# A change to a kernel

A Trainium2 kernel in Tile. Each change is traced through the code before it is run; then its result is given, and at the end why.

## The inputs

From the reference program:

~~~python
D_MODEL = 2048
BATCH = 1
SEQ = 512
DEPTH = 1
DEC_BATCH = 8
DEC_SEQ = 16
PAST_LEN = 512
CHUNK = 64
Q_BLOCK = 128
FOX_HEADS = 8
FOX_HEAD_DIM = 128
FOX_WIDTH = FOX_HEADS * FOX_HEAD_DIM
GDN_HEADS = 8
GDN_DK = 128
GDN_DV = 128
GDN_KEY_WIDTH = GDN_HEADS * GDN_DK
GDN_VAL_WIDTH = GDN_HEADS * GDN_DV
GDN_CONV_CH = 2 * GDN_KEY_WIDTH + GDN_VAL_WIDTH
CONV_W = 4
PLE_DIM = 256
LN_EPS = 1e-5
RMS_EPS = 1e-6
FOX_SCALE = FOX_HEAD_DIM ** -0.5
GDN_SCALE = GDN_DK ** -0.5
DEEPNORM_ALPHA = (2 * DEPTH) ** 0.25
DEEPNORM_BETA = (8 * DEPTH) ** -0.25
SEGMENTS = (FOX_WIDTH, FOX_WIDTH, FOX_WIDTH, FOX_HEADS, FOX_WIDTH,
            GDN_CONV_CH, GDN_HEADS, GDN_HEADS, GDN_VAL_WIDTH,
            D_MODEL, D_MODEL)
SPLIT_IDX = tuple(int(i) for i in np.cumsum(SEGMENTS)[:-1])
N_IN = int(sum(SEGMENTS))
kernel_name = 'fox_gdn_parallel_streaming_encoder'
~~~

The reference program's inputs, by name, type and shape:

~~~text
x_prompt: float32 [1, 512, 2048]
x_sample: float32 [8, 16, 2048]
cache_fox_k: float32 [1, 8, 512, 8, 128]
cache_fox_v: float32 [1, 8, 512, 8, 128]
cache_fox_logf: float32 [1, 8, 512, 8]
state_gdn_conv: float32 [1, 8, 3, 3072]
state_gdn: float32 [1, 8, 8, 128, 128]
p_prompt: float32 [1, 1, 512, 256]
p_sample: float32 [1, 8, 16, 256]
w_in: float32 [1, 2048, 12312]
fox_f_bias: float32 [1, 8]
gdn_conv_w: float32 [1, 4, 3072]
gdn_a_log: float32 [1, 8]
gdn_dt_bias: float32 [1, 8]
gdn_norm_w: float32 [1, 128]
w_out_fox: float32 [1, 1024, 2048]
w_out_gdn: float32 [1, 1024, 2048]
w_out: float32 [1, 2048, 2048]
ln_g: float32 [1, 2048]
ln_b: float32 [1, 2048]
w_pl_proj: float32 [1, 256, 2048]
w_pl_gate: float32 [1, 2048, 2048]
pl_norm_w: float32 [1, 2048]
~~~

## The kernel

This version passes the check below. Parts that the changes do not touch are left out, as marked.

~~~python
from collections import deque
from contextlib import ExitStack
import numpy as np
import concourse.bass as bass
import concourse.tile as tile
from concourse import mybir
F32 = mybir.dt.float32
F32R = mybir.dt.float32r
BF16 = mybir.dt.bfloat16
I32 = mybir.dt.int32
AF = mybir.ActivationFunctionType
ALU = mybir.AluOpType
AX = mybir.AxisListType
P = 128
DM = 2048
T = 640
NPT = 512
HALF = 320
H = 8
# ... lines 20 to 38 left out
class Kernel:
# ... lines 40 to 104 left out
    def until(self, cond):
        while not cond():
            self.clock += 0.88
            self.tick()
    def par(self, *gens):
        live = [[g, 0, 0.0] for g in gens]
# ... lines 111 to 126 left out
    def dps(self):
        return self.ps2.tile([P, 512], F32, tag="d", name="s", bufs=1)
    def banks_free(self):
        return not self.paced or all(self.read.get(x, 0.0) <= self.clock for x in self.banks[-self.nbanks:][:2])
    def zt(self, shape, tag, bufs=1, name=None):
        return self.zp.tile(shape, F32, tag=tag, name=name or tag, bufs=bufs)
# ... lines 133 to 194 left out
    def w_new(self, tag):
        pool = self.wp if tag == "wr" else self.zp
        return pool.tile([P, 1024], F32, tag=tag, name=tag, bufs=3)
# ... lines 198 to 202 left out
    def w_dma(self, half, lo=0, hi=1024):
# ... lines 204 to 248 left out
    def w_piece(self):
# ... lines 250 to 254 left out
        hi = self.wp.tile([P, 512], F32R, tag="wh", name="wh", bufs=self.PIECES)
        lo = self.wp.tile([P, 512], F32R, tag="wl", name="wl", bufs=self.PIECES)
# ... lines 257 to 272 left out
        hi, lo = self.wq[c, k // 4]
        s = slice((k % 4) * P, (k % 4) * P + P)
        return hi[:, s], lo[:, s]
    def split(self, src):
        nc = self.nc
        hi = self.xp.tile([P, T + 2], F32R, tag="xh", name="xh", bufs=KT)[:, 0:T]
        lo = self.xp.tile([P, T + 2], F32R, tag="xl", name="xl", bufs=KT)[:, 0:T]
# ... lines 280 to 282 left out
    def split_scaled(self, src, g, pair):
        nc = self.nc
        hi = self.xp.tile([P, T + 2], F32R, tag="xh", name="xh", bufs=KT)
        lo = self.xp.tile([P, T + 2], F32R, tag="xl", name="xl", bufs=KT)
# ... lines 287 to 324 left out
    def wide(self, banks, fin, after=None):
# ... lines 326 to 345 left out
    def pair(self, xf, fin, each=None, uv=None, half=False):
# ... lines 347 to 351 left out
        def run(i, form, bank, more=False):
# ... lines 353 to 356 left out
            for k in range(last + 1):
# ... lines 358 to 360 left out
                if half and ((c, i), 0) not in self.wq:
                    self.until(lambda: (self.w_ahead(), ((c, i), 0) in self.wq)[1])
# ... lines 363 to 502 left out
    def load_kv(self, h, what, j):
        store, t = (self.kc, "kc") if what == "k" else (self.vc, "vc")
# ... lines 505 to 507 left out
    def load_v(self, h):
        self.vn[h] = self.zt([P, 5, P], "vn", 2)
        self.nc.sync.dma_start(out=self.vn[h], in_=self.vd[:, :, h * P:(h + 1) * P].rearrange("t p d -> p t d"))
# ... lines 511 to 527 left out
    def fox(self, h, q, k):
# ... lines 529 to 531 left out
        sg = self.zt([P, T], "sg", 2)
        nc.sync.dma_start(out=sg, in_=self.sgf[h])
# ... lines 534 to 541 left out
        def parts(x, n, tag):
            hi = self.zp.tile([P, n], F32R, tag=tag + "h", name=tag + "h", bufs=1)
            lo = self.zp.tile([P, n], F32R, tag=tag + "l", name=tag + "l", bufs=1)
# ... lines 545 to 552 left out
        yield from self.par(self.fox_dec(h, q, k), self.fox_pro(h, q, k, qp, kp, sg))
    def fox_dec(self, h, q, k):
# ... lines 555 to 559 left out
        for par in range(2):
            for j in range(4):
                kc = self.kc[h, 2 * par + j // 2]
                nc.tensor.matmul(s1[32 * j:32 * j + 32, :], self.qpad[:, 2 * j + par, :],
                                 kc[:, (j % 2) * NPT:(j % 2 + 1) * NPT], start=(par == 0), stop=(par == 1))
# ... lines 565 to 572 left out
        self.qkdone[1] = h
# ... lines 574 to 591 left out
        while self.qkdone[0] < h:
# ... lines 593 to 595 left out
        vn = self.vn[h]
        od = self.dps()
        nc.tensor.matmul(od[:, 0:P], pn, vn[:, 4, :], start=True, stop=False, skip_group_check=True)
# ... lines 599 to 605 left out
        self.on = self.zt([P, P], "sq", 1, "on")
# ... lines 607 to 612 left out
    def fox_out(self, h, sg, og):
# ... lines 614 to 616 left out
        nc.vector.tensor_tensor(out=og[:, NPT:T], in0=pt[:, 0:P], in1=sg[:, NPT:T], op=ALU.mult)
        nc.sync.dma_start(out=self.ogd[h], in_=og)
        self.outdone = h
        yield 2
    def fox_pro(self, h, q, k, qp, kp, sg):
# ... lines 622 to 638 left out
        def output(i):
            vn = self.vn[h]
            ops = self.sps()
            for kb in range(i + 1):
                nc.tensor.matmul(ops[:, 0:P], vn[:, kb, :], pT[:, kb * P:(kb + 1) * P],
                                 start=(kb == 0), stop=(kb == i))
            sl = slice(i * P, (i + 1) * P)
            nc.vector.tensor_tensor(out=og[:, sl], in0=ops[:, 0:P], in1=sg[:, sl], op=ALU.mult)
# ... lines 647 to 654 left out
        def rest():
# ... lines 656 to 660 left out
            self.ends["gens"].append(self.fox_out(h, sg, og))
        for i in range(4):
            if i:
                if i == 2:
                    while self.outdone < h - 1:
# ... lines 666 to 672 left out
            if i == 2:
                self.qkdone[0] = h
# ... lines 675 to 685 left out
    def scale_e(self, re):
        nc = self.nc
        tags, e = [("kt", 2), ("vr", 2), ("lt", 2), ("qk", 2)], {}
# ... lines 689 to 743 left out
    def gdn(self, h, kq, v):
# ... lines 745 to 803 left out
        qk = self.zt([P, 5, P], "qk", 2)
        for t0 in (0, 2, 4):
# ... lines 806 to 812 left out
            for t in range(t0, min(t0 + 2, 5)):
# ... lines 814 to 816 left out
                nc.vector.scalar_tensor_tensor(out=qk[:, t, :], in0=pp[:, o + P:o + 256], scalar=rk[:, t:t + 1],
# ... lines 818 to 821 left out
        self.blocks["gens"].append(self.gdn_blocks(h, kq, lt, qk, gr, kt, vr, cs))
    def gdn_blocks(self, h, kq, lt, qk, qg, kt, vr, cs):
# ... lines 824 to 855 left out
        self.chunks["gens"].append(self.gdn_chunks(h, kq, lt, qk, qg, kt, vr, cs, u0, st))
    def gdn_chunks(self, h, kq, lt, qk, qg, kt, vr, cs, u0, st):
# ... lines 858 to 866 left out
        yield from self.par(self.gdn_pro(h, kq, lt, qk, qg, kt, vr, cs, u0),
                            self.gdn_dec(h, qk, kt, vr, cs, st))
        self.chdone = h
        self.ends["gens"].append(self.gdn_out(h, self.ob, cs))
    def gdn_out(self, h, ob, cs):
        nc = self.nc
        sg = self.zt([P, T], "og")
        nc.sync.dma_start(out=sg, in_=self.sgd[h])
# ... lines 875 to 889 left out
        og = sg
# ... lines 891 to 893 left out
        nc.vector.scalar_tensor_tensor(out=og[:, 0:NPT], in0=po, scalar=self.nw, in1=sg[:, 0:NPT],
# ... lines 895 to 897 left out
        nc.vector.scalar_tensor_tensor(out=og[:, NPT:T], in0=po[:, 0:P], scalar=self.nw, in1=sg[:, NPT:T],
# ... lines 899 to 906 left out
    def gdn_dec(self, h, qk, kt, vr, cs, st):
# ... lines 908 to 921 left out
        vn = self.zt([P, P], "vnd")
        nc.scalar.mul(vn, pd[:, 0:P], cs[:, 2, 4:5])
        vm = self.zt([P, 2, P], "vm")
        nc.gpsimd.tensor_tensor(out=vm, in0=vn[:, None, :].to_broadcast([P, 2, P]),
# ... lines 926 to 932 left out
        nc.tensor.matmul(pd[:, 0:P], qk[:, 4, :], vn, start=False, stop=True, skip_group_check=True)
# ... lines 934 to 948 left out
    def gdn_pro(self, h, kq, lt, qk, qg, kt, vr, cs, u0):
# ... lines 950 to 993 left out
        for t in range(4):
# ... lines 995 to 1008 left out
            vn = self.zt([P, P], "sq", 4, "vn")
            nc.scalar.mul(vn, pd[:, 0:P], cs[:, 2, t:t + 1])
            yield 2
            pd = self.sps()
            nc.tensor.matmul(pd[:, 0:P], kt[:, t, :], vn, start=True, stop=True)
# ... lines 1014 to 1022 left out
            nc.tensor.matmul(po[:, 0:P], qk[:, t, :], vn, start=(s is None), stop=True)
# ... lines 1024 to 1030 left out
    def run(self, ctx):
# ... lines 1032 to 1034 left out
        self.cst = ctx.enter_context(tc.tile_pool(name="cst", bufs=1))
        self.xp = ctx.enter_context(tc.tile_pool(name="xp", bufs=KT))
        self.wp = ctx.enter_context(tc.tile_pool(name="wp", bufs=2))
        self.ps = ctx.enter_context(tc.tile_pool(name="ps", bufs=4, space=bass.MemoryType.PSUM))
# ... lines 1039 to 1051 left out
        self.kc, self.vc, self.bias = {}, {}, {}
# ... lines 1053 to 1060 left out
        with tc.manual_schedule():
            with tc.tile_pool(name="ps2f", bufs=3, space=bass.MemoryType.PSUM) as self.ps2:
                with tc.tile_pool(name="zs", bufs=1) as self.zp:
                    self.front(work)
                with tc.tile_pool(name="zf", bufs=1) as self.zp:
                    self.phase_fox(work)
            with tc.tile_pool(name="ps2g", bufs=4, space=bass.MemoryType.PSUM) as self.ps2, \
                    tc.tile_pool(name="cs2", bufs=1) as c2, tc.tile_pool(name="zg", bufs=1) as self.zp:
# ... lines 1069 to 1073 left out
            with tc.tile_pool(name="ps2b", bufs=4, space=bass.MemoryType.PSUM) as self.ps2, \
                    tc.tile_pool(name="zb", bufs=1) as self.zp:
                self.tail()
    def values(self, g, temp, after=None):
# ... lines 1078 to 1088 left out
    def front(self, work):
        nc = self.nc
        raws = {}
        def tf(name):
            return self.zp.tile([P, T], F32, tag="tf", name=name, bufs=28)
# ... lines 1094 to 1107 left out
        wu = self.ps2.tile([P, 512], F32, tag="d", name="wu", bufs=1)
# ... lines 1109 to 1153 left out
        def sums(k):
# ... lines 1155 to 1161 left out
            t1 = self.zp.tile([P, 2, HALF], F32R, tag="tf", name="t1", bufs=28)
            th = self.zp.tile([P, T], F32R, tag="tf", name="th", bufs=28)
            tl = self.zp.tile([P, T], F32R, tag="tf", name="tl", bufs=28)
# ... lines 1165 to 1178 left out
        def gates(x, hf, z, u=None):
# ... lines 1180 to 1184 left out
            def close(n=self.ng + x):
                self.until(lambda: not work["gens"])
# ... lines 1187 to 1201 left out
                    pt = self.sps()[:, 0:len(ts) * P]
                    for j, t in enumerate(ts):
                        nc.tensor.transpose(pt[:, j * P:(j + 1) * P], m[x][:, t * P:(t + 1) * P], self.ident)
                    nc.scalar.copy(out=th[:, ts[0] * P:(ts[-1] + 1) * P], in_=pt)
                for d in (self.vd, self.o["fv"]):
                    nc.sync.dma_start(out=d[:, :, h * P:(h + 1) * P].rearrange("t p d -> p t d"),
                                      in_=th.rearrange("p (t d) -> p t d", d=P))
            if (x, hf) == (1, 0):
                soon.append(close)
            elif (x, hf) == (0, 1):
                late.append(close)
        def merges(x, hf, z, u=None):
            o = m[x][:, hf * HALF:(hf + 1) * HALF]
            if u is not None:
                nc.vector.tensor_tensor(out=o, in0=u, in1=z, op=ALU.add)
                z = o
            def close(n=self.nm + x):
                nc.scalar.activation(o, z, AF.Tanh, scale=0.5)
                if u is not None:
                    nc.sync.dma_start(out=self.md[n], in_=m[x])
            if (x, hf) == (0, 1):
                late.append(close)
            else:
                close()
        def heads(x, hf, z, u=None):
            o = m[x][:, hf * HALF:(hf + 1) * HALF]
            if u is not None:
                nc.vector.tensor_tensor(out=o, in0=u, in1=z, op=ALU.add)
            elif x:
                nc.scalar.copy(out=o, in_=z)
            else:
                nc.scalar.mul(o, z, FOX_SCALE)
            def close(h=self.APART[n - 6 - self.FRONT // 2]):
                if x == 0:
                    nc.scalar.mul(o, o, FOX_SCALE)
                nc.sync.dma_start(out=self.qkd[h, x], in_=m[x])
                if x:
                    nc.sync.dma_start(out=self.o["fk"][h], in_=m[x])
            if u is not None:
                late.append(close)
        self.ng = 0
        def weights():
            while work["gens"]:
                yield 1
            ws = self.zt([P, T], "nb", 1, "ws"), self.spare[1]
            yield from self.weight_sums([t[:, x:x + 256] for t in ws for x in (0, 256)], slice(0, 10), (6, 4, 2))
        self.sums["gens"].append(weights())
        for n in range(self.PAIRS):
            last = n == self.PAIRS - 1
            tiles = []
            def back(i, k):
                if (i, k) in ((0, 4), (1, 0)):
                    q = late if i else soon
                    while q:
                        q.popleft()()
                if not last:
                    return
                if i == 5 and k == 0:
                    for j in range(8):
                        if j % 3 == 0:
                            tiles.append(self.zt([P, 1024], "sr", 3, "xq"))
                        nc.sync.dma_start(out=tiles[-1][:, (j % 3) * HALF:(j % 3 + 1) * HALF],
                                          in_=self.i["xT"][2 * j][:, xb])
                if i == 6:
                    hi, lo = self.op[2 * k]
                    parts(tiles[k // 3][:, (k % 3) * HALF:(k % 3 + 1) * HALF], hi[:, xb], lo[:, xb])
            self.pair(xf, gates if n < 4 else vals if n < 6 else merges if n < 6 + self.FRONT // 2 else heads, back)
            if n < 4:
                self.ng += 2
            elif 6 <= n < 6 + self.FRONT // 2:
                self.nm += 2
        while late:
            late.popleft()()
        self.until(lambda: not self.sums["gens"])
    def phase_fox(self, work):
        nc = self.nc
        self.qpad = self.zt([P, 8, 32], "qpad")
        self.ppad = self.zt([P, 4, 8, 32], "ppad")
        nc.gpsimd.memset(self.qpad, 0.0)
        nc.gpsimd.memset(self.ppad, 0.0)
# ... lines 1282 to 1287 stand in the diff
        ws = self.zt([P, 1024], "ws")
        self.sums["gens"].append(self.weight_sums([ws[:, x:x + 256] for x in range(0, 1024, 256)], slice(10, 12),
                                                  (9, 7, 5, 20)))
        for h in range(H):
            qk = []
            if h in self.BETWEEN:
                self.mcol("eacc")
            for c in range(2):
# ... lines 1296 to 1303 stand in the diff
                    continue
                for hf in range(2):
                    sl = slice(hf * HALF, (hf + 1) * HALF)
                    if c == 0:
                        nc.scalar.mul(x[:, sl], acc[hf], FOX_SCALE)
                    else:
                        nc.scalar.copy(out=x[:, sl], in_=acc[hf])
                if c:
                    nc.sync.dma_start(out=self.o["fk"][h], in_=x)
            work["gens"].append(head(h, *qk))
        for _ in range(2 - len(self.BETWEEN)):
# ... lines 1315 to 1326 stand in the diff
                op.append((hi, lo))
        self.mcol("eacc", after=after)
        self.proj(0, op)
        self.proj(1, op)
        self.until(lambda: not self.sums["gens"])
        nc.sync.dma_start(out=self.sqd, in_=self.eacc)
    def mcol(self, tag, **kw):
        nc = self.nc
        acc = self.column(**kw)[0]
        m = self.zt([P, T], tag, 1, "m")
        for hf in range(2):
            nc.scalar.activation(m[:, hf * HALF:(hf + 1) * HALF], acc[hf], AF.Tanh, scale=0.5)
        nc.sync.dma_start(out=self.md[self.nm], in_=m)
        self.nm += 1
    def phase_gdn(self, conv, work):
        nc = self.nc
        re = self.zt([P, T], "dt", 1, "re")
        nc.sync.dma_start(out=re, in_=self.sqd)
        self.eye = self.zt([80, 8, 32], "eye")
        nc.sync.dma_start(out=self.eye.rearrange("p c i -> p (c i)"), in_=self.i["eye"])
        ws = self.zt([P, 684], "ws")
        self.sums["gens"].append(self.weight_sums([ws[:, x:x + 171] for x in range(0, 684, 171)], slice(12, None),
                                                  (8, 6, 4)))
        self.uu = self.zt([P, 5, P], "uu")
        self.t1 = self.zt([64, 4, 64], "t1")
        self.kpad = self.zt([P, 8, 32], "kpad")
        self.gpad = self.zt([P, 8, 32], "gpad")
        for x in (self.uu, self.t1, self.kpad, self.gpad):
            nc.gpsimd.memset(x, 0.0)
        self.kqs = [self.zt([P, 2, T], f"kq{i}") for i in range(2)]
        self.ready, self.done = [-1] * 3, [-1] * 3
        self.gdone = -1
        self.scaled, self.chdone, self.bdone = False, -1, -1
        self.ends["gens"].append(self.scale_e(re))
        self.untapped = 0
        for h in range(H):
            for c in range(4):
                acc = self.column()[0]
                kq = self.kqs[h % 2]
                if c == 1:
                    v = self.zt([P, T], "v")
                if c == 3:
                    sg = self.zt([P, T], "sg")
                    self.silu_evac(acc, sg, "gth")
                    nc.sync.dma_start(out=self.sgd[h], in_=sg)
                else:
                    self.until(lambda: self.untapped == 0)
                    ct = 8 * (0, 2, 1)[c] + h
                    self.untapped += 1
                    stp = self.strip_evac(acc, ct)
                    conv["gens"].append(self.conv_silu(stp, ct, h, c,
                                                       v if c == 1 else kq[:, 1 - c // 2, :]))
            if h == 7:
                self.every = 1
            work["gens"].append(self.gdn(h, kq, v))
            for _ in range(self.FILL[h] if h < 7 else self.FILL[7] - 2):
                self.mcol("sg")
        raw, nop = {}, [None] * KT
        due, order = deque(), (0, 2, 4, 6, 1, 3, 5, 7)
        def load(k, tag, to=raw):
            to[k] = self.zt([P, {"ws": 684, "lanes": 1024}.get(tag, T)], tag, 2 if tag in ("kt", "vr", "lt", "qk", "gr") else 1,
                            "ogr")[:, 0:T]
            nc.sync.dma_start(out=to[k], in_=self.ogd[k])
        def load1(i):
            load(order[i], ("strip", "cy", "sg")[i % 3])
            due.append((self.now + 8, i))
        def each1(s):
            if s == 8:
                self.until(lambda: not conv["gens"])
                nc.sync.dma_start(out=self.o["conv"], in_=self.tails)
            if s in (8, 10, 12):
                load1((s - 8) // 2)
        def take():
            i = due.popleft()[1]
            nop[order[i]] = self.split(raw[order[i]])
            if i + 3 < 8:
                load1(i + 3)
        def after(s):
            if due and due[0][0] <= self.now and due[0][1] <= s:
                take()
# ... lines 1407 to 1419 left out
        def form_splits(k, step):
# ... lines 1421 to 1423 left out
            t1 = self.xp.tile([P, T + 2], F32R, tag="xh", name="t1", bufs=KT)
            t2 = self.xp.tile([P, T + 2], F32R, tag="xl", name="t2", bufs=KT)
# ... lines 1426 to 1435 left out
        def forms():
# ... lines 1437 to 1447 left out
            load2(3, "sg")
# ... lines 1449 to 1454 left out
            load2(7, "sg")
# ... lines 1456 to 1474 left out
        self.until(lambda: len(xf["X11"]) == 4)
# ... lines 1476 to 1492 left out
        again = dict(zip(range(8, 15), ("dt", "v", "kt", "vr", "lt", "qk", "gr")))
        for n in range(self.PLAIN, 8):
            def each(i, k):
                if (i, k) == (1, 3):
                    store()
                if n in (5, 6) and k == 0 and i in (2, 3, 4, 5):
                    x = 4 * n - 14 + i
                    if x < 15:
                        self.until(lambda: self.gdone >= x - 8)
# ... lines 1502 to 1512 left out
        self.until(lambda: self.gdone == 7)
        nop[15] = self.split(self.last)
        self.until(lambda: self.gdone == 7 and not self.sums["gens"])
# ... lines 1516 to 1524 left out
    def e_evac(self, n, ps):
        nc = self.nc
        if n == 0:
            self.until(lambda: self.decdone == 7 and not self.sums["gens"])
            self.eacc = self.zt([P, T], "eacc")
            tiles = [self.zt([P, 1024], *x, "e")[:, 0:T] for x in (("kc", 4), ("kc", 4), ("ws", 1), *[("vc", 4)] * 4)]
# ... lines 1531 to 1584 left out
    def tail(self):
# ... lines 1586 to 1588 left out
        slots, where = deque(range(34)), {}
        def new(dt=F32, wide=False):
            i = slots.popleft()
            t = self.zp.tile([P, T + 4], dt, tag=f"t{i}", name="t", bufs=1)
# ... lines 1593 to 1612 left out
        tw, ab, tf, held = {}, {}, {}, {}
# ... lines 1614 to 1644 left out
        def even7():
            x = mg[14]
            hi = self.xp.tile([P, T + 2], F32R, tag="xh", name="xh", bufs=KT)[:, 0:T]
            lo = self.xp.tile([P, T + 2], F32R, tag="xl", name="xl", bufs=KT)[:, 0:T]
# ... lines 1649 to 1827 left out
        def flush(n):
            if n == 0:
                self.until(lambda: not self.work["gens"])
# ... lines 1831 to 2004 left out
    same = blk[:, None] == blk[None, :]
# ... lines 2006 to 2024 left out
        for j in range(8):
            eye[:, c, j, 8 * c + j] = 1.0
    return cb, smask, eye.reshape(80, 256)
def _layout(a):
    f = np.float32
    w_in = a["w_in"][0]
    off = np.cumsum([0, 1024, 1024, 1024, 8, 1024, 3072, 8, 8, 1024, 2048, 2048])
    seg = {n: w_in[:, off[i]:off[i + 1]] for i, n in
           enumerate(["q", "k", "v", "f", "ga", "qkv", "a", "be", "gb", "ma", "mb"])}
    bq, bk, bg = (_wblock(seg[n]) for n in ("q", "k", "ga"))
    gq, gk, gv = (_wblock(seg["qkv"][:, i * 1024:(i + 1) * 1024]) for i in range(3))
    gg = _wblock(seg["gb"])
    ma, mb = _wblock(seg["ma"]), _wblock(seg["mb"])
    bl = []
    m = [x for j in range(16) for x in (ma[j], mb[j])]
    bv = [seg["v"][:, g * 512:(g + 1) * 512].reshape(4, 4, P, 512).transpose(0, 2, 1, 3).reshape(4, P, DM)
          for g in range(1)]
    nf = Kernel.FRONT
    m_ = iter(m[nf + 3:])
    bl += [bq[0], bk[0], *bv[0]]
    for b in [*bg, *_wblock(seg["v"])[4:], *m[:nf], *[x[h] for h in Kernel.APART for x in (bq, bk)]]:
        bl.append(b.reshape(P, KT // 2, 2, P).transpose(0, 2, 1, 3).reshape(P, DM))
    rest = iter(m[nf:nf + 3])
    for h in range(1, H):
        bl += [next(rest) for _ in range(h in Kernel.BETWEEN)]
        if h not in Kernel.APART:
            bl += [bq[h], bk[h]]
    bl += rest
    pj = _wblock(a["w_pl_proj"][0])
    pj = [pj[8 * i:8 * i + 8].transpose(1, 0, 2).reshape(P, DM) for i in range(2)]
    bl += [pj[0], pj[1]]
    for h in range(H):
        bl += [gq[h], gv[h], gk[h], gg[h]]
        bl += [next(m_) for _ in range(Kernel.FILL[h])]
    for n in ("w_out_fox", "w_out_gdn"):
        wo = _wblock(a[n][0])
        if n == "w_out_fox":
            wo = [b if i < 2 * Kernel.PLAIN else b.reshape(P, 4, 2, P).transpose(0, 2, 1, 3).reshape(P, 1024)
                  for i, b in enumerate(wo)]
        bl += [np.concatenate([wo[2 * i], wo[2 * i + 1]], 1) for i in range(8)]
    for b in _wblock(a["w_out"][0]):
        bl.append(b.reshape(P, KT // 2, 2, P).transpose(0, 2, 1, 3).reshape(P, DM))
    gate = list(_wblock(a["w_pl_gate"][0]))
    bl += gate[:Kernel.GATES]
    for b in gate[Kernel.GATES:]:
        bl.append(b.reshape(P, KT // 2, 2, P).transpose(0, 2, 1, 3).reshape(P, DM))
    w = np.stack(bl).reshape(len(bl), P, 2, 1024).transpose(0, 2, 1, 3).reshape(2 * len(bl), P, 1024)
    x = np.concatenate([a["x_prompt"][0], a["x_sample"].reshape(P, DM)], 0)
    pp = np.concatenate([a["p_prompt"][0, 0], a["p_sample"][0].reshape(P, 256)], 0)
    wsm = np.zeros((DM, 32), f)
    wsm[:, 0:8], wsm[:, 8:16], wsm[:, 16:24] = seg["f"], seg["a"], seg["be"]
    kc = a["cache_fox_k"][0][:, ::-1].transpose(2, 3, 0, 1)
    kc = kc.reshape(H, P, 2, 2, 2, NPT).transpose(0, 4, 2, 1, 3, 5).reshape(H, 4, P, 1024)
    vc = a["cache_fox_v"][0][:, ::-1].reshape(8, 4, P, H, P)
    vc = vc.transpose(3, 0, 2, 1, 4).reshape(H, 2, 2, 2, P, 4, P)
    vc = vc.transpose(0, 3, 1, 4, 2, 5, 6).reshape(H, 4, P, 1024)
    lf = a["cache_fox_logf"][0][:, ::-1].transpose(2, 0, 1)
    lfr = np.concatenate([np.zeros((H, 8, 1), f), lf[:, :, :-1]], 2).reshape(64, NPT)
    conv = a["state_gdn_conv"][0].transpose(2, 0, 1).reshape(24, P, 24).transpose(1, 0, 2)
    cvec = np.zeros((P, 145), f)
    cvec[:, 0:96] = a["gdn_conv_w"][0].T.reshape(24, P, 4).transpose(1, 0, 2).reshape(P, 96)
    cvec[:, 96] = a["gdn_norm_w"][0]
    cvec[:, 97:113] = a["ln_g"][0].reshape(16, P).T
    cvec[:, 113:129] = a["ln_b"][0].reshape(16, P).T
    cvec[:, 129:145] = a["pl_norm_w"][0].reshape(16, P).T
    rowb = np.zeros((32, 4), f)
    rowb[0:8, 0], rowb[8:16, 0], rowb[8:16, 1] = a["fox_f_bias"][0], a["gdn_dt_bias"][0], a["gdn_a_log"][0]
    rowb[:, 2] = -1.0
    rowb[8:16, 2] = 1.0
    rowb[0:8, 3], rowb[8:32, 3] = 1.0, -1.0
    rowb = np.tile(rowb, (4, 1))
    cb, smask, eye = _consts()
    arr = {"w": w, "xT": x.T.reshape(KT, P, T), "pT": pp.T.reshape(2, P, T),
           "wsm": wsm.reshape(KT, P, 32).transpose(1, 0, 2), "kc": kc, "vc": vc, "lfr": lfr, "conv": conv,
           "st": a["state_gdn"][0].transpose(1, 2, 0, 3), "cvec": cvec, "rowb": rowb, "cb": cb, "smask": smask,
           "eye": eye}
    return {n: np.ascontiguousarray(v, dtype=f) for n, v in arr.items()}
_OUTS = {"y": (KT, P, T), "fk": (H, P, T), "fv": (5, P, 1024), "logf": (H, T), "conv": (P, 24, 27),
         "stp": (H, P, P), "sts": (H, P, 8, P)}
def kernel(**inputs):
# ... lines 2105 to 2111 stand in the diff
        Kernel(tc, ins, outs).run(ctx)
    res = _run(nc, [{f"in_{n}": v for n, v in arr.items()}], core_ids=[0]).results[0]
    g = {n: np.asarray(res[f"out_{n}"]) for n in _OUTS}
    y = g["y"].reshape(DM, T).T
    def heads(z):
        z = z.transpose(2, 0, 1)
        return z[:NPT].reshape(1, 1, NPT, H, P), z[NPT:].reshape(1, 8, 16, H, P)
    kp, ks = heads(g["fk"])
    fv = g["fv"].reshape(T, H, P)
    vp, vs = fv[:NPT].reshape(1, 1, NPT, H, P), fv[NPT:].reshape(1, 8, 16, H, P)
    lf = g["logf"].T
    cv = g["conv"].transpose(1, 0, 2).reshape(3072, 27)
    outs = (y[:NPT].reshape(1, NPT, DM), y[NPT:].reshape(8, 16, DM),
            kp, vp, lf[:NPT].reshape(1, 1, NPT, H), cv[:, 0:3].T.reshape(1, 1, 3, 3072),
            g["stp"].reshape(1, 1, H, P, P),
            ks, vs, lf[NPT:].reshape(1, 8, 16, H),
            cv[:, 3:27].reshape(3072, 8, 3).transpose(1, 2, 0).reshape(1, 8, 3, 3072),
            g["sts"].transpose(2, 0, 1, 3).reshape(1, 8, H, P, P))
    return tuple(np.ascontiguousarray(o) for o in outs)
~~~

## The check

Each version is built for the chip and then run in the instruction-level simulator with its race detector on. The run must end, and the outputs must be finite and agree with the reference within bounds. A version can fail by a data race, a semaphore race, a deadlock, NaN or inf, wrong values, a read of memory that it has not written, or a refusal by the build. The simulator fills memory that was never written with NaN and refuses most reads of bytes that still belong to an earlier tile. Tile gives a tile its slot at its first write; tiles of one tag take their slots in the order in which the code first writes them, while other ready work may be reordered; a deadlock over slots is found when the kernel is built.

## Change 1, to the kernel above

~~~diff
--- before.py
+++ after.py
@@ -1282,6 +1282,7 @@
         self.foxdone = self.outdone = self.decdone = -1
         self.qkdone = [-1, -1]
         def head(h, *a):
+            self.begun = h
             yield from self.fox(h, *a)
             self.foxdone = h
         self.vn = {}
@@ -1296,8 +1297,8 @@
                 stored = (h, c) in self.qkd
                 if not stored:
                     acc = self.column()[0]
-                self.until(lambda: min(self.qkdone) >= h - 2)
-                x = self.zt([P, T], "qk"[c], 2)
+                self.until(lambda: min(self.qkdone) >= h - 3)
+                x = self.zt([P, T], "qk"[c], 3)
                 qk.append(x)
                 if stored:
                     nc.sync.dma_start(out=x, in_=self.qkd[h, c])
@@ -1315,12 +1316,13 @@
             self.mcol("eacc")
         op, pr = [], []
         for k in range(2):
-            pr.append(self.zt([P, 1024], "kc", 4, "pr")[:, 0:T])
+            pr.append(self.zt([P, T], f"pr{k}"))
             nc.sync.dma_start(out=pr[k], in_=self.i["pT"][k])
         def after(s):
             if s in (12, 14):
-                hi = self.zp.tile([P, T], F32R, tag=("q", "sg")[s // 14], name="ph", bufs=2)
-                lo = self.zp.tile([P, T], F32R, tag=("k", "vn")[s // 14], name="pl", bufs=2)
+                self.until(lambda: self.begun == 7 and self.outdone >= 6 * (s // 14))
+                hi = self.zp.tile([P, T], F32R, tag=("q", "sg")[s // 14], name="ph", bufs=(3, 2)[s // 14])
+                lo = self.zp.tile([P, T], F32R, tag=("k", "vn")[s // 14], name="pl", bufs=(3, 2)[s // 14])
                 src = pr[(s - 12) // 2]
                 nc.scalar.copy(out=hi, in_=src)
                 nc.vector.tensor_tensor(out=lo, in0=src, in1=hi.bitcast(F32), op=ALU.subtract)
@@ -2105,7 +2107,7 @@
     import concourse.bacc as _bacc
     from concourse.bass_utils import run_bass_kernel_spmd as _run
     arr = _layout({k: np.asarray(v) for k, v in inputs.items()})
-    nc = _bacc.Bacc("TRN2", target_bir_lowering=False, num_devices=1)
+    nc = _bacc.Bacc("TRN2", target_bir_lowering=False, num_devices=1, dynamic_dma_scratch_size=1024)
     ins = {n: nc.dram_tensor(f"in_{n}", v.shape, F32, kind="ExternalInput").ap() for n, v in arr.items()}
     outs = {n: nc.dram_tensor(f"out_{n}", s, F32, kind="ExternalOutput").ap() for n, s in _OUTS.items()}
     with tile.TileContext(nc) as tc, ExitStack() as ctx:
~~~

### Trace

**Step 1. The diff, hunk by hunk.**
- `head` sets `self.begun = h` before it delegates to `self.fox`. This is a Python-side counter and emits no instruction.
- The guard on new q and k tiles goes from `h - 2` to `h - 3`. Tags "q" and "k" of pool `zf` go from 2 to 3 slots of [128, 640] F32.
- The `pr` tiles leave tag "kc" (4 slots of [P, 1024]) for new tags "pr0" and "pr1", one slot each of [P, 640].
- `after(s)` gains a wait on `begun` and `outdone`. The `bufs` for "q" and "k" become 3, and those for "sg" and "vn" stay 2.
- `Bacc` gets `dynamic_dma_scratch_size=1024`.

**Step 2. Is `begun` set before it is read?**
No initial value is printed next to `self.foxdone = self.outdone = self.decdone = -1`. The only read is in `after`, passed to `self.mcol("eacc", after=after)`, which follows the head loop. In that loop the trip h = 7 ran `self.until(lambda: min(self.qkdone) >= h - 3)`, so both entries of `qkdone` reached 4. They start at -1 and are set to a head's number inside that head's `fox`, which runs only after `self.begun = h`. So `begun` is at least 4 by then, and no missing attribute arises.

**Step 3. The q and k ring.**
The writes of tag "q" come in order h = 0 to 7, then `ph` as the ninth.
- h = 0, 1, 2: the guards ask for -3, -2, -1, all true at the start; three fresh slots are taken.
- h = 3: the guard asks for `min(qkdone) >= 0`, and the slot wanted is head 0's.
- h = 5: it asks for 2, and the slot is head 2's.
- h = 7: it asks for 4, and the slot is head 4's.

The old form paired distance 2 with 2 slots; the new one pairs 3 with 3. Does `qkdone` come after the last read of q and k? Its two settings are printed (`self.qkdone[0] = h` at i == 2 and `self.qkdone[1] = h` in `fox_dec`), but the reads between are partly left out. The relation between a head's mark and its own reads is not altered: a slot is requested only after its previous owner has set both marks. Any hardware wait on those reads comes from Tile's own dependency tracking.

**Step 4. Does running one head further ahead overwrite anything else?**
The main loop may now emit head h while h - 2 is still open. In its own printed lines the loop writes x, the DRAM output `fk[h]`, the PSUM of `self.column()` and, through `mcol`, the tag "eacc" and `md[self.nm]`. None is indexed by head parity; x has three slots. The stored heads read `self.qkd[h, c]`, written earlier in `front`. The K, V and gate tiles are requested within the head's generator code (`load_v`, `sg`), which the wider guard does not advance. The list `qk` is fresh in each trip and unpacked into `head(h, *qk)`, so no late-binding mix-up exists. No second buffer becomes exposed.

**Step 5. The `pr` tiles.**
Two tiles are requested under `f"pr{k}"`, "pr0" and "pr1", each filled by `nc.sync.dma_start(out=pr[k], in_=self.i["pT"][k])`. `pT` is `reshape(2, P, T)`, so each source is [128, 640] and the shapes match. The former slice `[:, 0:T]` is no longer needed. The reader is `src = pr[(s - 12) // 2]`: s = 12 gives 0 and s = 14 gives 1. Each slot has one tile in the phase, so no release wait is needed. Removing two tiles from "kc" leaves fewer tiles to take that tag's four slots, which takes away a possible wait.

**Step 6. `after` at s = 12.**
`s // 14` is 0, so the condition is `begun == 7` and `outdone >= 0`. Then `hi` goes to tag "q" with bufs 3 and `lo` to "k" with bufs 3, agreeing with the other requests. The ninth tile of each wants the slot of head 5. Is head 5 finished with q and k? Heads are appended to `work["gens"]` in order. How many of them `tick` keeps live is left out. If one runs at a time, heads 0 to 6 have finished; if two interleave, head 5 has. Heads 6 and 7 keep the other two slots, so q[7] is not displaced while head 7 still reads it.

**Step 7. `after` at s = 14.**
`s // 14` is 1, giving tags "sg" and "vn", bufs 2, and `outdone >= 6`. `sg` of head 6 is last read by `in1=sg[:, NPT:T]` in `fox_out`, just before `self.outdone = h`. The attention output of head 6, which reads `vn[6]`, precedes `fox_out`, which `rest` appends after it. Could head 7's own `sg` be requested after `ph`? Lines 529 to 531 are left out, so a yield before it is not excluded. Then `ph` takes head 5's slot and head 7 takes head 6's, which is also finished. Both orders leave two live tiles for two slots. The same reasoning covers "vn", [P, 5, P] against [P, 640].

**Step 8. Can the new `until` spin for ever?**
`until` advances `self.clock` and calls `tick`, so paced generators go on. Head 7 has its q and k already emitted, as the loop ended before this call. For `outdone >= 6`, `fox_out(6)` must run from `ends`; head 7 itself already depends on that through `while self.outdone < h - 1`. The condition does not ask for `outdone == 7`, and it never needs the column that is being built. That column holds its PSUM banks during the wait, but `fox` takes its `sps` and `dps` results from elsewhere as far as printed: `dps` uses `ps2`, while `sps` is left out. Nested `until` calls from column callbacks occur elsewhere, in `each1`. No cycle is visible.

**Step 9. Space and the scratch.**
Growth in `zf` per partition: two extra q/k slots, 2 × 2560 = 5120 bytes, and two `pr` tiles, 5120 bytes, making 10240. The scratch falls from 16384 to 1024, freeing 15360. The sum of the phase cannot be formed, but the net is 5120 bytes in favour.

Does anything need the scratch? The Trainium skill's SBUF page calls the 16 KiB the SWDGE descriptor ring carveout, and its DMA page says HWDGE has no SBUF ring. Every printed transfer is `nc.sync.dma_start`; the printed `nc.gpsimd` calls are `memset` and `tensor_tensor`. A GpSimd DMA in the left-out lines is not shown.

**Step 10. Operands.**
`nc.scalar.copy(out=hi, in_=src)` and the vector subtract keep their forms: SBUF tiles, 640 columns, start partition 0. No new engine instruction is added.

**Step 11. Forecast.**
No fault follows from the printed lines. The riskiest access is the write of `hi` and `lo` into the rings "q", "k", "sg" and "vn" while heads 6 and 7 may be open; `self.begun == 7 and self.outdone >= 6 * (s // 14)` closes it. The remaining doubts are a stall in that wait and the smaller scratch. The version is expected to pass.

Verdict before the run: it passes the check (chance of passing: 84 in 100).

### Result

The version passed the check. It also gave the right result on a Trainium2 chip.

## Why change 1 passed

A near version deadlocked:

~~~text
DeadlockException: Deadlock detected!
Tile ph_9412 (needed by I-9414, InstTensorCopy from kernel.py::1327) is waiting for a slot of tag 'sg' of pool 'zf' (bufs=2); all of that tag's slots are held by sg_9008, sg_9333.
If the tiles on a line above must be live at the same time, raise bufs= for their tag or give some of them another tag.
  line 2113, in kernel: with tile.TileContext(nc) as tc, ExitStack() as ctx:
~~~

From that version to this one:

~~~diff
--- before.py
+++ after.py
@@ -1321,5 +1321,5 @@
         def after(s):
             if s in (12, 14):
-                self.until(lambda: self.begun == 7)
+                self.until(lambda: self.begun == 7 and self.outdone >= 6 * (s // 14))
                 hi = self.zp.tile([P, T], F32R, tag=("q", "sg")[s // 14], name="ph", bufs=(3, 2)[s // 14])
                 lo = self.zp.tile([P, T], F32R, tag=("k", "vn")[s // 14], name="pl", bufs=(3, 2)[s // 14])
~~~

The weak place is the write of `ph` at s = 14 into tag "sg", which has two slots. Each head's `fox` also takes an "sg" tile, last read in `fox_out` by `in1=sg[:, NPT:T]`, just before `self.outdone = h`.

In the near version the wait was only `self.begun == 7`. That holds as soon as head 7 starts, while `fox_out` of head 6 may not have been emitted. The message shows `ph_9412` waiting for a slot of 'sg' with both held, by sg_9008 and sg_9333, likely those of heads 6 and 7. Tiles of one tag are first written in the order in which the code writes them, and the remaining reads of head 6's tile are emitted after the `ph` copy. The slot can then never come free, likely because later work queues behind that blocked copy.

The added `self.outdone >= 6 * (s // 14)` asks for `outdone >= 6` at s = 14, so the last read of head 6's "sg" tile is already in the program before `ph` asks for its slot. At s = 12 it asks only for `outdone >= 0`; there `begun == 7` and the third slot of "q" and "k" serve.

The rule comes from the stated slot rule of Tile and from the message.

The trace in hindsight. The forecast was right. Step 7 decided it: `fox_out` of head 6 ends its reads of "sg" before `outdone` reaches 6.



Recounted: the guard at h = 7 asks for 4; `6 * (s // 14)` gives 0 and 6; growth is 5120 + 5120 = 10240 bytes against 15360 freed. Step 5 is right that each `pr` tag holds one tile.

Steps 3, 6, 7 and 8 rested partly on left-out lines: the reads of q and k, the number of live heads, the place of head 7's `sg`, and `sps`. Step 9 left open whether an unseen GpSimd DMA needs the scratch. The result settles the stall and the space, and the chip run the smaller scratch for this kernel. Step 8 feared a wait that spins; the near run shows the opposite danger, a wait too short.

To carry over. When a later tile borrows a tag from a software-paced ring under `tc.manual_schedule()`, check that the emission of the borrower waits until the last read of the slot's previous owner has been emitted, not merely until the last user of the ring has begun, or raise `bufs` for the tag or give the borrower another tag.
